# A change to a kernel

A Trainium2 kernel in Tile. Each change is traced through the code before it is run; then its result is given, and at the end why.

## The inputs

From the reference program:

~~~python
D_MODEL = 1024
BATCH = 1
SEQ = 256
DEPTH = 2
DEC_BATCH = 1
DEC_SEQ = 32
PAST_LEN = 128
CHUNK = 64
N_META = 16
QBLOCK = 128
MLA_HEADS = 4
MLA_Q_LORA = 256
MLA_KV_LORA = 128
MLA_NOPE = 64
MLA_ROPE = 32
MLA_V = 64
ROPE_THETA = 10000.0
SB_HEADS = 4
SB_DH = 64
DIFF_HEADS = 4
DIFF_DQK = 32
DIFF_DV = 64
DSA_HEADS = 4
DSA_DH = 64
IDX_HEADS = 8
IDX_DIM = 32
DSA_TOPK = 256
N_BRANCH = 4
BR_W = 256
D_FF = 4 * D_MODEL
T5_BUCKETS = 32
T5_MAX_DIST = 128
LN_EPS = 1e-5
RMS_EPS = 1e-6
NEG_INF = -1e30
DN_ALPHA = (2 * DEPTH) ** 0.25
DN_BETA = (8 * DEPTH) ** -0.25
IN_SIZES = (MLA_Q_LORA, MLA_KV_LORA, MLA_ROPE,
            SB_HEADS * SB_DH, SB_HEADS * SB_DH, SB_HEADS * SB_DH,
            DIFF_HEADS * 2 * DIFF_DQK, DIFF_HEADS * 2 * DIFF_DQK, DIFF_HEADS * DIFF_DV,
            DSA_HEADS * DSA_DH, DSA_HEADS * DSA_DH, DSA_HEADS * DSA_DH,
            IDX_HEADS * IDX_DIM, IDX_DIM, IDX_HEADS,
            N_BRANCH * D_MODEL)
D_IN = int(sum(IN_SIZES))
~~~

The reference program's inputs, by name, type and shape:

~~~text
x_prompt: float32 [1, 256, 1024]
x_sample: float32 [1, 32, 1024]
cache_mla_kv: float32 [2, 1, 128, 128]
cache_mla_pe: float32 [2, 1, 128, 32]
cache_sb_k: float32 [2, 1, 128, 4, 64]
cache_sb_v: float32 [2, 1, 128, 4, 64]
cache_diff_k: float32 [2, 1, 128, 4, 2, 32]
cache_diff_v: float32 [2, 1, 128, 4, 64]
cache_dsa_k: float32 [2, 1, 128, 4, 64]
cache_dsa_v: float32 [2, 1, 128, 4, 64]
cache_dsa_kidx: float32 [2, 1, 128, 32]
meta: float32 [16, 1024]
ln_in_g: float32 [1024]
ln_in_b: float32 [1024]
w_in: float32 [2, 1024, 7112]
mla_qnorm_g: float32 [2, 256]
mla_w_uq: float32 [2, 256, 384]
mla_kvnorm_g: float32 [2, 128]
mla_w_uk: float32 [2, 128, 4, 64]
mla_w_uv: float32 [2, 128, 4, 64]
diff_lambda: float32 [2, 4, 32]
diff_subln_g: float32 [2, 64]
rel_bias: float32 [32, 8]
w_br: float32 [2, 4, 256, 1024]
w_out: float32 [2, 1024, 1024]
ln1_g: float32 [2, 1024]
ln1_b: float32 [2, 1024]
w_ff1: float32 [2, 1024, 4096]
b_ff1: float32 [2, 4096]
w_ff2: float32 [2, 4096, 1024]
b_ff2: float32 [2, 1024]
ln2_g: float32 [2, 1024]
ln2_b: float32 [2, 1024]
~~~

## The kernel

This version passes the check below. Parts that the changes do not touch are left out, as marked.

~~~python
import math
from contextlib import ExitStack
import numpy as np
import concourse.bass as bass
import concourse.tile as tile
from concourse import mybir
from concourse._compat import with_exitstack
F32 = mybir.dt.float32
F32R = mybir.dt.float32r
BF16 = mybir.dt.bfloat16
AF = mybir.ActivationFunctionType
OP = mybir.AluOpType
AX = mybir.AxisListType
PSUM = bass.MemoryType.PSUM
L = 2
D = 1024
KT = 8
NM, NP, NS, NPAST = 16, 256, 32, 128
TP = NM + NP
T = TP + NS
KW = TP + NPAST + NS
ALPHA = (2 * L) ** 0.25
RMS_EPS, LN_EPS = 1e-6, 1e-5
NEG = -1e30
TOPK_P, TOPK_S = 64, (NPAST + NS) // 4
RL = 335
RP = RL + 64
CG = [(16 + 64 * c, 80 + 64 * c) for c in range(4)]
PLACE = [0, 1, 3, 2]
C_ID, C_DUP64, C_DUP32, C_BLK, C_CS, C_SEL = 0, 128, 256, 384, 512, 512
C_N = C_CS + 304
P_LN = 16
P_QN, P_KVN, P_SUB, P_L1G, P_L1B, P_F1B, P_F2B, P_L2G, P_L2B, P_N = 0, 2, 3, 4, 12, 20, 52, 60, 68, 76
BLK = {}
# ... lines 35 to 38 left out
NCH = sum(v[1] for v in BLK.values())
OUTS = {'y': (D, T), 'ckv': (L, 128, T), 'kpe': (L, 32, T), 'sbk': (L, 256, T), 'sbv': (L, T, 256),
        'dfk': (L, 256, T), 'dfv': (L, T, 256), 'dsk': (L, 256, T), 'dsv': (L, T, 256), 'ki': (L, 32, T)}
@with_exitstack
def trunk(ctx: ExitStack, tc, I, O):
    nc = tc.nc
    PE, ACT, DVE, POOL, SP = nc.tensor, nc.scalar, nc.vector, nc.gpsimd, nc.sync
    ep = lambda *a, **k: ctx.enter_context(tc.tile_pool(*a, **k))
# ... lines 47 to 52 left out
    def bank2(name):
        return ps.tile([128, 2, 512], F32, name=name, tag="at", bufs=2)
    def bank(name):
        return ps.tile([128, 512], F32, name=name, tag="mm", bufs=4)
    def a_tile(shape, name, dt=F32):
        return sb.tile(shape, dt, name=name, tag="a", bufs=8)
    def g_tile(shape, name, dt=F32):
        return sb.tile(shape, dt, name=name, tag="g", bufs=8)
    def o_tile(shape, name, dt=F32):
        return sb.tile(shape, dt, name=name, tag="o", bufs=4)
    def e_tile(shape, name, dt=F32):
        return sb.tile(shape, dt, name=name, tag="e", bufs=7)
    def s_tile(shape, name):
        return sb.tile(shape, F32, name=name, tag="s", bufs=12)
    def behind(inst, first):
        if first is not None:
            tc.add_manual_dep(inst.ins, first.ins.name, mybir.DependencyInfo(
                mybir.DependencyClass.NoSync, mybir.DependencyReason.DATA), reason="issue order")
        return inst
    vec = cst.tile([128, P_LN + L * P_N], F32, name="vec")
    con = cst.tile([128, C_N], F32, name="con")
# ... lines 74 to 78 left out
    CS = con[:, C_CS:C_CS + T]
    ones = cst.tile([128, 128], F32, name="ones")
    trir = cst.tile([128, 128], F32R, name="trir")
    DVE.memset(ones, 1.0 / D)
    nones = cst.tile([128, 128], F32R, name="nones")
    DVE.tensor_scalar(nones, ones, -1.0 * D, None, op0=OP.mult)
    negb = cst.tile([128, 512], BF16, name="negb")
    identb = cst.tile([128, 128], BF16, name="identb")
    dupb = cst.tile([128, 128], BF16, name="dupb")
    xh = cst.tile([128, KT, T + 2], F32R, name="xh")
    xl = cst.tile([128, KT, T + 2], F32R, name="xl")
    PT0 = cst.tile([128, 4, TP], F32, name="PT0")
    PT1 = cst.tile([128, 4, 192], F32, name="PT1")
    PT2 = cst.tile([128, 4, 96], F32, name="PT2")
    PTP = cst.tile([128, 4, 32], F32, name="PTP")
    dscr = dr.tile([2, 2, 128, RP + 1], F32, name="dscr")
    bias_c = [[cst.tile([128, 2, w], F32, name=f"bc{b}{c}") for c, (_, w) in enumerate(CG)] for b in range(2)]
    bias_s = [cst.tile([128, NPAST + NS], F32, name=f"bs{b}") for b in range(2)]
    bias_m = [cst.tile([128, NM], F32, name=f"bm{b}") for b in range(2)]
    tabs = {}
    def table(b):
        tab = tabs[b] = g_tile([128, 2, RL], "tab")
        p = bank2("tabp")
        for j in range(2):
            for half in range(2):
                h = 4 * b + PLACE[2 * j + half]
                PE.matmul(p[64 * half:64 * half + 64, j, :RL], rb[:, RL + h:RL + h + 1].to_broadcast([32, 64]),
                          rb[:, 0:RL], start=True, stop=True)
        DVE.tensor_copy(tab, p[:, :, :RL])
    def setup_lane():
        yield
        SP.dma_start(con, I['con'])
        yield
        negf, tri = e_tile([128, 512], "negf"), e_tile([128, 128], "tri")
        SP.dma_start(tri, I['tri'])
        SP.dma_start(negf, I['neg'])
# ... lines 115 to 118 left out
        for b in (1, 0):
# ... lines 120 to 126 left out
            for c in (3, 2, 1, 0):
                q0, w = CG[c]
                SP.dma_start(bias_c[b][c], bass.AP(tensor=dscr.tensor, offset=base + 64 + 271 - q0,
                                                   ap=[[RP, 128], [128 * (RP + 1), 2], [1, w]]))
            for t, w, k in ((bias_s[b], NPAST + NS, 271 - NPAST), (bias_m[b], NM, 271)):
                for j in range(2):
                    SP.dma_start(t[64 * j:64 * j + 64], bass.AP(
# ... lines 134 to 138 left out
        def __init__(self, l, name, i, mm, after=None, now=False, pre=None, mid=None, lo=DVE, hold=0, lag=1, one=None):
            self.l, self.c, self.mm, self.after, self.pre, self.mid = l, BLK[name][0] + i, mm, after, pre, mid
            self.lo, self.hold, self.lag, self.one, self.n = lo, hold, 0 if now else lag, one, 0
    def load(st):
        st.raw = wp.tile([128, 1024], F32, name="raw", tag="raw", bufs=4)
        SP.dma_start(st.raw, I['w'][st.l, st.c])
    def split(st):
        st.hi = wp.tile([128, 1024], F32R, name="whi", tag="whi", bufs=3)
        exp, last = Norm.chain
        Norm.chain = (None, None)
        behind(ACT.activation(st.hi, st.raw, AF.Copy), exp)
        st.lo_t = wp.tile([128, 1024], F32R, name="wlo", tag="wlo", bufs=3)
        behind(st.lo.tensor_tensor(st.lo_t, st.raw, st.hi.bitcast(F32), OP.subtract), last if st.lo is DVE else None)
    def mm3(out, st, wcol, mh, ml, start, stop):
        PE.matmul(out, st.hi[:, wcol], mh, start=start, stop=False)
        PE.matmul(out, st.hi[:, wcol], ml, start=False, stop=False)
        PE.matmul(out, st.lo_t[:, wcol], mh, start=False, stop=stop)
    def rsqrt(v, n, out=None):
        y = out if out is not None else e_tile([128, T], "y")[:, :n]
        ACT.activation(y, v, AF.Ln)
        rsqrt.exp = ACT.activation(y, y, AF.Exp, scale=-0.5)
        DVE.scalar_tensor_tensor(v, v, -0.5, y, op0=OP.mult, op1=OP.mult)
        DVE.tensor_tensor(v, v, y, OP.mult)
        rsqrt.last = DVE.scalar_tensor_tensor(y, v, 1.5, y, op0=OP.add, op1=OP.mult)
        return y
    class Norm:
        chain = (None, None)
        def __init__(self, r, c0, g, b):
            self.r, self.c0, self.g, self.b = r, c0, g, b
            t = g_tile([128, 2, T], "nsum")
            self.s = [t[:, i] for i in range(2)]
        def rk(self, kt):
            return self.r[kt // 4][:, kt % 4, self.c0:T]
        def part(self, kt, eng, operand=True):
            if operand:
                self.operand_of(kt)
            self.sums(kt, eng, eng)
        def operand_of(self, kt):
            c0, g, r = self.c0, vec[:, self.g + kt:self.g + kt + 1], self.rk(kt)
            if kt == 0:
                for a, sign in ((0, -1.0), (1, 1.0)):
                    gb, h = vec[:, self.g + 8 * a:self.g + 8 * a + 8], xh[:, :, T + a]
                    ACT.activation(h, gb, AF.Copy, scale=sign)
                    DVE.scalar_tensor_tensor(xl[:, :, T + a], gb, sign, h.bitcast(F32), op0=OP.mult, op1=OP.subtract)
            ACT.activation(xh[:, kt, c0:T], r, AF.Copy, scale=g)
            DVE.scalar_tensor_tensor(xl[:, kt, c0:T], r, g, xh[:, kt, c0:T].bitcast(F32),
                                     op0=OP.mult, op1=OP.subtract)
        def sums(self, kt, e2, e1):
            r = self.rk(kt)
            s1, s2 = (s[:, self.c0:] for s in self.s)
            if kt == 0:
                ACT.activation(s2, r, AF.Square)
                e1.tensor_copy(s1, r)
            else:
                sq = e_tile([128, T], "sq")[:, self.c0:]
                ACT.activation(sq, r, AF.Square)
                Norm.last_sum = e1.tensor_tensor(s1, s1, r, OP.add)
                e2.tensor_tensor(s2, s2, sq, OP.add)
        def sums_early(self, kt):
            r, s1 = self.rk(kt), self.s[0]
            if kt == 0:
                self.sq, self.p = [], bank2("st")
            sq = self.s[1] if kt == 4 else e_tile([128, T], "sq")
            ACT.activation(sq, r, AF.Square)
            self.sq.append(sq)
# ... lines 204 to 209 left out
        def square_sum(self, kt):
            PE.matmul(self.p[:, 1, :T], ones, self.sq[kt], start=kt == 0, stop=kt == 4, skip_group_check=True)
        def stats(self):
# ... lines 213 to 216 left out
            else:
                p = bank2("st")
                for i in range(2):
                    PE.matmul(p[:, i, c0:T], ones, self.s[i][:, c0:], start=True, stop=True)
            self.mu, self.rs = (s[:, c0:] for s in self.s)
            v, mm = (e_tile([128, T], k)[:, c0:] for k in ("v", "mm"))
            ACT.activation(mm, p[:, 0, c0:T], AF.Square)
            ACT.activation(self.mu, p[:, 0, c0:T], AF.Copy)
# ... lines 225 to 228 left out
        def center(self, kt, eng):
            i = eng.tensor_tensor(self.rk(kt), self.rk(kt), self.mu, OP.subtract)
            if eng is DVE:
                behind(i, self.last_u)
            return i
        def scale(self, kt, eng):
            eng.tensor_tensor(self.rk(kt), self.rk(kt), self.rs, OP.mult)
        def gain(self, kt):
            DVE.scalar_tensor_tensor(self.rk(kt), self.rk(kt), vec[:, self.g + kt:self.g + kt + 1], self.rs,
                                     op0=OP.mult, op1=OP.mult)
        def operand(self, kt):
            b, h = vec[:, self.b + kt:self.b + kt + 1], xh[:, kt, self.c0:T]
            ACT.activation(h, self.rk(kt), AF.Identity, bias=b)
            DVE.scalar_tensor_tensor(xl[:, kt, self.c0:T], self.rk(kt), b, h.bitcast(F32),
                                     op0=OP.add, op1=OP.subtract)
        def fold(self, p, a, scale=1.0, bias=None):
            c0 = self.c0
            gb = s_tile([128, 2], "gb")
            if bias is None:
                DVE.tensor_scalar(gb[:, 1:2], p[:, T + 1:T + 2], scale, None, op0=OP.mult)
            else:
                DVE.tensor_tensor(gb[:, 1:2], p[:, T + 1:T + 2], bias, OP.add)
            u = e_tile([128, T], "u")
            self.last_u = behind(DVE.scalar_tensor_tensor(u[:, a:], self.mu[:, a - c0:], p[:, T:T + 1], p[:, a:T],
                                                          op0=OP.mult, op1=OP.add), self.last)
            return u, gb[:, 1:2]
    norm = [None]
    def layer(l):
# ... lines 257 to 260 left out
        R = {}
        done = set()
        lock = [None]
        def add(*a, **k):
            steps.append(Step(l, *a, **k))
            return steps[-1]
        def feat(name, i, after, width, fold=False, **k):
            box = {}
            def one(st, kt, k):
                if st.n == 0:
                    box['p'] = bank("fp")
                w = slice(c0 if width == 'q' else 0, T + 2 if fold else T)
                PE.matmul(box['p'][:, w], (st.lo_t if k == 2 else st.hi)[:, 128 * kt:128 * kt + 128],
                          (xl if k == 1 else xh)[:, kt, w], start=st.n == 0, stop=st.n == 3 * KT - 1)
                st.n += 1
            def mm(st, half):
                for kt in range(4 * half, 4 * half + 4):
                    for k in range(3):
                        one(st, kt, k)
            k['one'] = one
            return add(name, i, mm, lambda st: after(box['p']), **k)
        def q_after(dst, scale, nrm):
            def after(p):
                if nrm is None:
                    ACT.activation(dst()[:, c0:T], p[:, c0:T], AF.Copy, scale=scale)
                else:
                    u, b = nrm.fold(p, c0, scale)
                    DVE.tensor_tensor(u[:, c0:], u[:, c0:], nrm.rs[:, c0 - nrm.c0:], OP.mult)
                    ACT.activation(dst()[:, c0:T], u[:, c0:], AF.Identity, scale=scale, bias=b)
            return after
        def k_after(t, j, out_name, past):
            def after(p):
                k = t()
                ACT.activation(k[:, j, 0:TP], p[:, 0:TP], AF.Copy)
                DVE.tensor_copy(k[:, j, TP + NPAST:KW], p[:, TP:T])
                o = O[out_name][l].rearrange("(j p) t -> p j t", p=128)
                SP.dma_start(o[:, j, 0:TP], k[:, j, 0:TP])
                SP.dma_start(o[:, j, TP:T], k[:, j, TP + NPAST:KW])
            return after
        def v_steps(blk, key, **kw):
            def after(i):
                def f(p):
                    t = R[key, i] = sb.tile([128, T], F32, name="vf", tag="vf", bufs=1)
                    ACT.activation(t, p[:, 0:T], AF.Copy)
                    done.add((key, i))
                return f
            for i in range(2):
                feat(blk, i, after(i), 'k', **kw)
# ... lines 309 to 329 left out
        GROUPS = [3, 2, 1, 0, 's'] + (['m'] if l == 0 else [])
        hr = lambda h: slice(64 * (h % 2), 64 * (h % 2) + 64)
        def scores(g, qf, kf, sel=None):
            p = bank2("sc")
            if g in ('s', 'm'):
                q0, k0, w = (TP, TP, NPAST + NS) if g == 's' else (0, 0, NM)
                for h in range(4):
                    o = 32 * PLACE[h]
                    PE.matmul(p[o:o + 32, 0, :w], qf(h, slice(q0, q0 + 32)), kf(h, slice(k0, k0 + w)),
                              start=True, stop=True)
                return p[:, 0:1, :w], w
            q0, w = CG[g]
            if sel is not None:
                r = slice(64 * (g % 2), 64 * (g % 2) + 64)
                for j in range(2):
                    PE.matmul(p[:, j, :w], dupb[r], sel[r, :w], start=True, stop=False, skip_group_check=True)
            for h in range(4):
                j, o = h // 2, 64 * (PLACE[h] % 2)
                PE.matmul(p[o:o + 64, j, :w], qf(h, slice(q0, q0 + 64)), kf(h, slice(0, w)),
                          start=sel is None, stop=True, skip_group_check=True)
            return p[:, :, :w], w
        def softmax(src, n, w):
            mx = s_tile([128, 2], "mx")
            DVE.tensor_reduce(mx[:, :n], src, axis=AX.X, op=OP.max, negate=True)
            sm = s_tile([128, 2], "sm")
            e = e_tile([128, 2, w], "e")
            for j in range(n):
                ACT.activation(e[:, j], src[:, j], AF.Exp, bias=mx[:, j:j + 1], accum_out=sm[:, j:j + 1])
            rc = s_tile([128, 2], "rc")
            DVE.reciprocal(rc[:, :n], sm[:, :n])
            for j in range(n):
                DVE.tensor_scalar(e[:, j], e[:, j], rc[:, j:j + 1], None, op0=OP.mult)
            return e
        def put_pt(g, e, w):
            p = bank("tp")
            def turn(c, j, k0, kn):
                off = 0 if kn > 64 or k0 == 0 else 64
                PE.transpose(p[0:off + kn, c:c + 128], e[:, j, k0 - off:k0 + kn], ident)
                return p[off:off + kn]
# ... lines 369 to 373 left out
            if g == 'm':
                PE.matmul(p[0:16, 0:128], e[:, 0, 0:16], ident, start=True, stop=True)
                DVE.tensor_copy(PT0[0:16, :, 0:16], p[0:16, 0:128].rearrange("k (h q) -> k h q", h=4)[:, :, 0:16])
                return
            q0 = CG[g][0]
            tiles = [(PT0, 0, 0, min(w, 128))]
            if w > 128:
# ... lines 381 to 383 left out
            for t in (tiles[:2], tiles[2:]):
                if t and t[0][0] is PT2:
                    yield
                    p = bank("tp")
                rows = [[turn(256 * i + 128 * j, j, k0, kn) for j in range(2)][0]
                        for i, (_, _, k0, kn) in enumerate(t)]
                for i, (pt, qoff, k0, kn) in enumerate(t):
                    dst = pt[0:kn, :, q0 - qoff:q0 - qoff + 64]
                    src = rows[i][:, 256 * i:256 * i + 256].rearrange("k (h q) -> k h q", h=4)
                    if i == 0:
                        ACT.activation(dst, src, AF.Copy)
                    else:
                        DVE.tensor_copy(dst, src)
        def pipeline(units, front, lag=2):
            q = []
            for u in units:
                q.append(front(u))
                if len(q) > lag:
                    a = q.pop(0)
                    if a:
                        yield from put_pt(*a)
                yield
            for a in q:
                if a:
                    yield from put_pt(*a)
                yield
        def av_pt(vt):
            return lambda h: [(vt[:, 0, 64 * h:64 * h + 64], PT0[:, PLACE[h], c0:TP], c0, TP),
                              (vt[:, 1, 64 * h:64 * h + 64], PT1[:, PLACE[h]], 80, TP),
                              (vt[:, 2, 64 * h:64 * h + 64], PT2[:, PLACE[h]], 208, T),
                              (vt[:, 3, 64 * h:64 * h + 64], PTP[:, PLACE[h]], TP, T)]
        def av_pair(p, j, terms):
            tt = [terms(2 * j), terms(2 * j + 1)]
            n = len(tt[0])
            for i in range(n):
                for half in range(2):
                    vv, pp, a, b = tt[half][i]
                    PE.matmul(p[64 * half:64 * half + 64, j, a:b], vv, pp, start=i == 0, stop=True,
                              skip_group_check=True)
        def av(terms):
            po = bank2("av")
            for j in range(2):
                av_pair(po, j, terms)
            return po
        def o_put(key, src):
            o = R[key] = o_tile([128, 2, 2, T], key, F32R)
            ACT.activation(o[:, 0, :, c0:], src, AF.Copy)
            DVE.tensor_tensor(o[:, 1, :, c0:], src, o[:, 0, :, c0:].bitcast(F32), OP.subtract)
            done.add(key)
        def need(*keys):
            while not all(k in done for k in keys):
                yield
        def take(name):
            while lock[0] is not None:
                yield
            lock[0] = name
        def rope(p, scale, a, out):
            DVE.scalar_tensor_tensor(out, p[64:96, a:T], scale, CS[64:96, a:], op0=OP.mult, op1=OP.mult)
            t = e_tile([128, T], "t2")[64:96, a:]
            DVE.scalar_tensor_tensor(t, p[96:128, a:T], scale, CS[96:128, a:], op0=OP.mult, op1=OP.mult)
            POOL.tensor_tensor(out, out, t, OP.add)
        def misc_after(p):
# ... lines 446 to 453 left out
            SP.dma_start(O['ki'][l][:, TP:T], kiT[0:32, TP + NPAST:KW])
            wiT = R['wiT'] = e_tile([128, T], "wiT")
            DVE.tensor_copy(wiT[32:64], p[32:64, 0:T])
            R['SEL'] = g_tile([128, 864 + T], "SEL")
            KPE = R['KPE'] = R['SEL'][:, 864:]
# ... lines 459 to 461 left out
        def lane_d():
# ... lines 463 to 468 left out
            for c in range(4):
                r = 64 * (c % 2)
                PE.matmul(pw[r:r + 64, 8 * (c // 2):8 * (c // 2) + 8], wiT[32:64, CG[c][0]:CG[c][0] + 64],
                          con[32:64, C_SEL:C_SEL + 8], start=True, stop=True)
            for qd in range(4):
                PE.matmul(pw[32 * qd:32 * qd + 32, 16:18], wiT[32:64, TP:T],
                          con[32:64, C_SEL + 8 + 2 * qd:C_SEL + 10 + 2 * qd], start=True, stop=True)
            WI = sb.tile([128, 18], F32, name="WI", tag="WI", bufs=1)
            DVE.tensor_copy(WI, pw[:, 0:18])
            WB = CG[3][1]
            sels = {'s': R['SEL'][:, 0:NPAST + NS]}
            for b in range(2):
                w = CG[2 * b + 1][1]
                sels[b] = R['SEL'][:, 160 + 160 * b:160 + 160 * b + (w + 1) // 2].bitcast(BF16)
            rounds = []
            def run_rounds(n):
                for f in rounds[:n]:
                    f()
                del rounds[:n]
            def index(b, part, acc, w):
                p = bank2("ix")
                if b == 's':
                    for s in range(2):
# ... lines 492 to 495 left out
                else:
                    for half in range(2):
                        for s in range(2):
                            h = 2 * part + s
                            r, q0 = 32 * (h % 4), CG[2 * b + (half + s) % 2][0]
                            o = 64 * ((half + s) % 2)
                            PE.matmul(p[o:o + 64, s, :w], DQ[r:r + 32, 2 + h // 4, q0:q0 + 64],
                                      kiT[r:r + 32, 0:w], start=True, stop=True)
                    cols = [8 * b + 4 * s + part for s in range(2)]
                rl = e_tile([128, 2, w], "rl")
                ACT.activation(rl, p[:, :, :w], AF.Relu)
                for s in range(2):
# ... lines 508 to 512 left out
            def select(b, acc, w):
                wk = [sb.tile([128, WB], F32, name="wk", tag="wk", bufs=1)[:, :w], acc]
# ... lines 515 to 518 left out
                else:
                    DVE.memset(acc[0:64, CG[2 * b][1]:w], -1e38)
                n = (TOPK_S if b == 's' else TOPK_P) // 8
                def rnd(i):
                    def f():
                        src, dst = wk[1 - i % 2], wk[i % 2]
                        m8 = s_tile([128, 8], "m8")
                        DVE.max(m8, src)
                        DVE.match_replace(dst, in_to_replace=m8, in_values=src, imm_value=-3e38)
                        if i == n - 1:
                            DVE.tensor_scalar(sels[b], dst, -1e38, NEG, op0=OP.is_gt, op1=OP.mult)
                    return f
                rounds.extend(rnd(i) for i in range(n))
            for b in (1, 0, 's'):
                w = NPAST + NS if b == 's' else CG[2 * b + 1][1]
                acc = sb.tile([128, WB], F32, name="acc", tag="acc", bufs=1)[:, :w]
                for part in range(1 if b == 's' else 4):
                    index(b, part, acc, w)
                    yield
                if b == 's':
                    yield
                select(b, acc, w)
                for _ in range(3):
                    run_rounds(3)
                    yield
            while rounds:
                run_rounds(3)
                yield
            yield from need('DK')
            yield from take('D')
            def front(g):
                src, w = scores(g, lambda h, c: DQ[hr(h), h // 2, c], lambda h, c: R['DK'][hr(h), h // 2, c],
                                None if g in ('s', 'm') else sels[g // 2])
                n = src.shape[1]
                s = e_tile([128, 2, w], "s")
                if g == 'm':
                    DVE.tensor_tensor(s[:, 0], src[:, 0], bias_m[1], OP.add)
                elif g == 's':
                    POOL.tensor_tensor(s[:, 0], bias_s[1], sels['s'], OP.add)
                    DVE.tensor_tensor(s[:, 0], src[:, 0], s[:, 0], OP.add)
                else:
                    DVE.tensor_tensor(s, src, bias_c[1][g], OP.add)
                return g, softmax(s[:, :n], n, w), w
            yield from pipeline(GROUPS, front)
            yield from need('VD')
            po = av(av_pt(R['VD']))
            lock[0] = None
            o_put('oD', po[:, :, c0:T])
        lam_init = 0.8 - 0.6 * math.exp(-0.3 * l)
        def lane_c():
            yield from need('CQ')
            yield
            lt = e_tile([128, 2, 32], "lt")
            lv = e_tile([128, 2, 2, 32], "lv")
            SP.dma_start(lv, I['lam'][l].rearrange("(o a b) c -> o a b c", o=1, a=2).to_broadcast([128, 2, 2, 32]))
            yield
            yield
            DVE.tensor_tensor(lt, lv[:, :, 0], lv[:, :, 1], OP.mult)
            lam = sb.tile([128, 4], F32, name="lam", tag="lam", bufs=1)
            DVE.tensor_reduce(lam[:, 0:2], lt, axis=AX.X, op=OP.add)
            ACT.activation(lam[:, 0:2], lam[:, 0:2], AF.Exp)
            DVE.tensor_tensor(lam[:, 2:3], lam[:, 1:2], lam[:, 0:1], OP.subtract)
            DVE.tensor_scalar(lam[:, 2:3], lam[:, 2:3], -lam_init, None, op0=OP.add)
            DVE.tensor_scalar(lam[:, 3:4], pcol(P_SUB), 1.0 - lam_init, None, op0=OP.mult)
            yield from need('CK', 'CQ')
            yield from take('C')
            CQ, CK = R['CQ'], R['CK']
            cur = {}
            def rows(src, bias, w, out):
                s = e_tile([128, 2, w], "s")
                DVE.tensor_tensor(s, src, bias[:, None, :].to_broadcast([128, 2, w]), OP.add)
                mx = s_tile([128, 2], "mx")
                DVE.tensor_reduce(mx, s, axis=AX.X, op=OP.max, negate=True)
                sm = s_tile([128, 2], "sm")
                for i in range(2):
                    ACT.activation(s[:, i], s[:, i], AF.Exp, bias=mx[:, i:i + 1], accum_out=sm[:, i:i + 1])
                rc = s_tile([128, 2], "rc2")
                DVE.reciprocal(rc, sm)
                DVE.tensor_tensor(rc[:, 1:2], rc[:, 1:2], lam[:, 2:3], OP.mult)
                DVE.tensor_scalar(s[:, 0], s[:, 0], rc[:, 0:1], None, op0=OP.mult)
                DVE.scalar_tensor_tensor(out, s[:, 1], rc[:, 1:2], s[:, 0], op0=OP.mult, op1=OP.add)
            def front(u):
                g, j = u
                p = bank2("sc")
                if g in ('s', 'm'):
                    q0, k0, w = (TP, TP, NPAST + NS) if g == 's' else (0, 0, NM)
                    for h in range(4):
                        for i in range(2):
                            r, o = 64 * (h % 2) + 32 * i, 32 * PLACE[h]
                            PE.matmul(p[o:o + 32, i, :w], CQ[r:r + 32, h // 2, q0:q0 + 32],
                                      CK[r:r + 32, h // 2, k0:k0 + w], start=True, stop=True)
                    bias = bias_s[0] if g == 's' else bias_m[0]
                else:
                    q0, w = CG[g]
                    for i in range(2):
                        for half in range(2):
                            r, o = 64 * half + 32 * i, 64 * (PLACE[2 * j + half] % 2)
                            PE.matmul(p[o:o + 64, i, :w], CQ[r:r + 32, j, q0:q0 + 64],
                                      CK[r:r + 32, j, 0:w], start=True, stop=True)
                    bias = bias_c[0][g][:, j]
                if j == 0:
                    cur['e'] = e_tile([128, 2, w], "e")
                rows(p[:, :, :w], bias, w, cur['e'][:, j])
                if g in ('s', 'm') or j == 1:
                    return g, cur['e'], w
            units = [(g, j) for g in GROUPS for j in range(1 if g in ('s', 'm') else 2)]
            yield from pipeline(units, front)
            yield from need('VC')
            po = av(av_pt(R['VC']))
            lock[0] = None
            oc = o_tile([128, 2, T], "oc")[:, :, c0:]
            DVE.tensor_copy(oc, po[:, :, c0:T])
            sqs = []
            for j in range(2):
                sq = e_tile([128, T], "sqc")
                ACT.activation(sq[:, c0:], po[:, j, c0:T], AF.Square)
                sqs.append(sq)
            yield
            pr = bank2("rms")
            for j in range(2):
                PE.matmul(pr[:, j, c0:T], blk64, sqs[j][:, c0:], start=True, stop=True)
            for j in range(2):
                v = e_tile([128, T], "v")[:, c0:]
                DVE.tensor_scalar(v, pr[:, j, c0:T], RMS_EPS, None, op0=OP.add)
                rs = rsqrt(v, T - c0)
                DVE.scalar_tensor_tensor(oc[:, j], oc[:, j], lam[:, 3:4], rs, op0=OP.mult, op1=OP.mult)
            yield
            o_put('oC', oc)
        def lane_b():
            yield from need('BK', 'BQ')
            BQ, BK = R['BQ'], R['BK']
            PIECES = ((0, 0, 128, 0, TP, 0), (0, 128, 128, 128, TP, 272), (0, 240, 32, 240, TP, 416),
                      (32, TP + NPAST, 32, TP, T, 448), (0, TP, 128, TP, T, 480))
            aw = []
            for j in range(2):
                pz = bank2("z")
                tt = []
                hi = o_tile([128, 2, 512], "thi", F32R)
                for half in range(2):
                    PE.matmul(pz[:, half], identb, negb, start=True, stop=True, skip_group_check=True)
                for p0, k0, kn, qa, qb, o0 in PIECES:
                    for half in range(2):
                        r = slice(64 * half, 64 * half + 64)
                        PE.matmul(pz[p0:p0 + kn, half, o0:o0 + qb - qa], BK[r, j, k0:k0 + kn], BQ[r, j, qa:qb],
                                  start=False, stop=True, skip_group_check=True)
                for half in range(2):
                    z = pz[:, half]
                    t = e_tile([128, 512], "t")
                    ACT.activation(t, z, AF.Abs)
                    ACT.activation(t, t, AF.Exp, scale=-1.0)
                    ACT.activation(t, t, AF.Ln, bias=1.0)
                    DVE.scalar_tensor_tensor(t, z, 0.0, t, op0=OP.max, op1=OP.add)
                    th, tl = hi[:, half], sb.tile([128, 512], F32R, name="tl", tag="tl", bufs=2)
                    ACT.activation(th, t, AF.Copy)
                    DVE.tensor_tensor(tl, t, th.bitcast(F32), OP.subtract)
                    tt.append((th, tl))
# ... lines 675 to 699 left out
        def ckv_after(p):
            R['lat'] = g_tile([128, 4, T], "lat")
            t = R['ckr'] = R['lat'][:, 0]
            ACT.activation(t, p[:, 0:T], AF.Copy)
            sq = R['cks'] = R['lat'][:, 1]
            ACT.activation(sq, p[:, 0:T], AF.Square)
            done.add('ackv')
        def cq_after(j):
            def after(p):
                if j == 0:
                    R['cq'] = g_tile([128, 2, T], "cq")
                    R['cqs'] = [None, None]
                ACT.activation(R['cq'][:, j, c0:], p[:, c0:T], AF.Copy)
                sq = R['cqs'][j] = R['lat'][:, 2 + j]
                ACT.activation(sq[:, c0:], p[:, c0:T], AF.Square)
                if j == 1:
                    POOL.tensor_tensor(sq[:, c0:], sq[:, c0:], R['cqs'][0][:, c0:], OP.add)
                    done.add('acq')
            return after
        def lane_a0():
# ... lines 720 to 726 left out
            PE.matmul(pr[:, 0:T], ones, R['cks'], start=True, stop=True)
            v = e_tile([128, T], "v")
            DVE.tensor_scalar(v, pr[:, 0:T], 8.0, RMS_EPS, op0=OP.mult, op1=OP.add)
            rs = rsqrt(v, T)
# ... lines 731 to 739 left out
            PE.matmul(pr[:, c0:T], ones, R['cqs'][1][:, c0:], start=True, stop=True)
            v = e_tile([128, T], "v")[:, c0:]
            DVE.tensor_scalar(v, pr[:, c0:T], 4.0, RMS_EPS, op0=OP.mult, op1=OP.add)
            rs = rsqrt(v, T - c0)
# ... lines 744 to 752 left out
            KA = R['KA'] = [a_tile([96, 2, KW], f"KA{i}") for i in range(2)]
# ... lines 754 to 767 left out
            POOL.memset(vt[64:128, 2], 0.0)
            p = bank2("va")
            for k0, p0, kn, i in ((0, 0, 128, 0), (128, 0, 128, 1), (240, 0, 32, 2), (TP + NPAST, 32, 32, 2),
                                  (TP, 0, 128, 3)):
# ... lines 772 to 777 left out
        def lane_a():
            yield from need('QA', 'VA')
            yield from take('A')
            QA, KA, vt = R['QA'], R['KA'], R['VA']
            def front(g):
                src, w = scores(g, lambda h, c: QA[:, h, c], lambda h, c: KA[h // 2][:, h % 2, c])
                return g, softmax(src, src.shape[1], w), w
            yield from pipeline(GROUPS, front)
            po = av(av_pt(vt))
            lock[0] = None
            o_put('oA', po[:, :, c0:T])
        def uq_mm(st, half):
            assert 'cqr' in done
            if half == 0:
                R['QA'] = a_tile([96, 4, T], "QA")
            cqr, QA, sc = R['cqr'], R['QA'], 96.0 ** -0.5
            for h in (0, 1) if half == 0 else (2, 3):
                p = bank("uq")
                for k in range(2):
                    mm3(p[:, c0:T], st, slice(512 * k + 128 * h, 512 * k + 128 * h + 128),
                        cqr[:, 0, k, c0:], cqr[:, 1, k, c0:], k == 0, k == 1)
                ACT.activation(QA[0:64, h, c0:], p[0:64, c0:T], AF.Copy, scale=sc)
                rope(p, sc, c0, QA[64:96, h, c0:])
            if half == 1:
                done.add('QA')
        def d_pre():
            R['DQ'] = a_tile([128, 4, T], "DQ")
            qq = a_tile([128, 4, T], "CBQ")
            R['CQ'], R['BQ'] = qq[:, 0:2], qq[:, 2:4]
        def mark(f, key):
            def after(p):
                f(p)
                done.add(key)
            return after
# ... lines 812 to 814 left out
        def apply1():
            for kt in range(8):
                nm.center(kt, DVE)
        def apply2():
            for kt in range(8):
                nm.gain(kt)
        feat('dq', 0, q_after(qcol('DQ', 0), 0.125, nm), 'q', fold=True, pre=apply1)
        feat('dq', 1, q_after(qcol('DQ', 1), 0.125, nm), 'q', fold=True, pre=apply2)
        feat('cq', 0, q_after(qcol('CQ', 0), 32.0 ** -0.5, nm), 'q', fold=True)
        feat('cq', 1, mark(q_after(qcol('CQ', 1), 32.0 ** -0.5, nm), 'CQ'), 'q', fold=True)
        feat('bq', 0, q_after(qcol('BQ', 0), 0.125, nm), 'q', fold=True)
        feat('bq', 1, mark(q_after(qcol('BQ', 1), 0.125, nm), 'BQ'), 'q', fold=True)
        def misc_pre():
            for kt in range(8):
                nm.operand(kt)
            if c0:
                POOL.memset(R['BQ'][:, :, 0:c0], 0.0)
            R['kiT'] = sb.tile([128, KW], F32, name="kiT", tag="ki", bufs=1)
            SP.dma_start(R['kiT'][:, TP:TP + NPAST], I['pki'][l])
            R['DK'] = a_tile([128, 2, KW], "DK")
            SP.dma_start(R['DK'][:, :, TP:TP + NPAST], I['pk'][l, 0])
# ... lines 836 to 838 left out
        def ck_pre():
            R['CK'] = a_tile([128, 2, KW], "CK")
            SP.dma_start(R['CK'][:, :, TP:TP + NPAST], I['pk'][l, 2])
# ... lines 842 to 845 left out
        def bk_pre():
            R['BK'] = a_tile([128, 2, KW], "BK")
            SP.dma_start(R['BK'][:, :, TP:TP + NPAST], I['pk'][l, 1])
# ... lines 849 to 852 left out
        def gate_step(n, d, **k):
            def after(p):
                if d % 4 == 0:
                    gates[n, d // 4] = g_tile([128, 4, T], "gt")
                t = gates[n, d // 4][:, :, c0:]
                DVE.tensor_scalar(t[:, d % 4], p[:, c0:T], -80.0, None, op0=OP.max)
                if d % 2:
                    h = t[:, d % 4 - 1:d % 4 + 1]
                    ACT.activation(h, h, AF.Exp, scale=-1.0)
                    ACT.activation(h, h, AF.Ln, bias=1.0)
                    ACT.activation(h, h, AF.Exp, scale=-1.0)
                if d % 4 == 3:
                    done.add(('g', n, d // 4))
# ... lines 866 to 921 left out
            def mm(st, half):
                if half == 0:
                    box['p'] = bank("op")
                if d == 0 and half == 0:
                    R['r'] = [a_tile([128, 4, T], "r") for _ in range(2)]
                    n1['n'] = Norm(R['r'], c0, pv + P_L1G, pv + P_L1B)
                for kt in range(4 * half, 4 * half + 4):
                    mm3(box['p'][:, c0:T], st, slice(128 * kt, 128 * kt + 128), R['mh', kt // 4][:, kt % 4, c0:],
                        R['ml', kt // 4][:, kt % 4, c0:], kt == 0, kt == KT - 1)
            def after(st):
                n = n1['n']
                r = n.rk(d)
                DVE.scalar_tensor_tensor(r, xl[:, d, c0:T].bitcast(F32), ALPHA, box['p'][:, c0:T],
                                         op0=OP.mult, op1=OP.add)
                DVE.scalar_tensor_tensor(r, xh[:, d, c0:T].bitcast(F32), ALPHA, r, op0=OP.mult, op1=OP.add)
                n.part(d, DVE if d == 7 else POOL)
# ... lines 938 to 941 left out
        def ff1_step(f):
            box = {}
            def mm(st, half):
                if half == 0:
                    box['p'] = bank("f1")
                    if f == 0:
                        R['ht'] = {}
                    if f % 4 == 0:
                        al = o_tile if f < 8 else a_tile if f < 20 else g_tile
                        for part in range(2):
                            R['ht'][f // 4, part] = al([128, 4, T], "ht", F32R)
                for kt in range(4 * half, 4 * half + 4):
                    mm3(box['p'][:, c0:T + 2], st, slice(128 * kt, 128 * kt + 128), xh[:, kt, c0:], xl[:, kt, c0:],
                        kt == 0, kt == KT - 1)
            def after(st):
                n = n1['n']
                u, b = n.fold(box['p'], c0, bias=pcol(P_F1B + f))
                u = u[:, c0:]
                times = POOL.tensor_tensor(u, u, n.rs, OP.mult)
                def rest():
                    ACT.activation(u, u, AF.Relu, bias=b)
                    ACT.activation(u, u, AF.Square)
                    ACT.activation(hh(0, f), u, AF.Copy)
                    DVE.tensor_tensor(hh(1, f), u, hh(0, f).bitcast(F32), OP.subtract)
# ... lines 966 to 972 left out
            def mid():
                if f == 1:
                    n1['n'].stats()
            def pre():
                if f == 3:
                    ag = R['ag'] = sb.tile([128, 2, 8], F32, name="ag", tag="ag", bufs=1)
                    DVE.tensor_scalar(ag[:, 0], vec[:, pv + P_L1G:pv + P_L1G + 8], ALPHA, None, op0=OP.mult)
                    DVE.scalar_tensor_tensor(ag[:, 1], vec[:, pv + P_L1B:pv + P_L1B + 8], ALPHA,
                                             vec[:, pv + P_F2B:pv + P_F2B + 8], op0=OP.mult, op1=OP.add)
# ... lines 982 to 984 left out
        def ff2_step(d, cidx):
            def mm(st, half):
                if half == 0 and cidx == 0:
                    R['p2'] = bank("f2")
                    if d == 0:
                        last = l + 1 == L
                        n1['m'] = Norm(R['r'], c0, pv + P_L2G, pv + P_L2B)
                        norm[0] = n1['m']
                for i in range(4 * half, 4 * half + 4):
                    f = 8 * cidx + i
                    mm3(R['p2'][:, c0:T], st, slice(128 * i, 128 * i + 128), hh(0, f), hh(1, f), f == 0, f == 31)
                if half == 1 and cidx == 3:
                    R['pp', d] = R['p2']
            def after(st):
                m = n1['m']
                DVE.tensor_tensor(m.rk(d), m.rk(d), R['pp', d][:, c0:T], OP.add)
                if d == 7 and l + 1 == L:
                    m.sq = e_tile([128, T], "sq")[:, c0:]
                    ACT.activation(m.sq, m.rk(7), AF.Square)
                else:
                    m.part(d, DVE if d == 7 else POOL, operand=l + 1 < L)
# ... lines 1006 to 1011 left out
    def chain(*gens):
        for g in gens:
            yield from g
            yield
    warm = bank("warm")
    for _ in range(10):
# ... lines 1018 to 1025 left out
        def __init__(self, l):
            self.l = l
        def __getattr__(self, k):
            return getattr(late[self.l], k)
# ... lines 1030 to 1037 left out
    def load_x(kt, eng):
        eng.dma_start(r0[kt // 4][:, kt % 4], xr[:, kt])
    def load_half(st, h, eng):
        if h == 0:
            st.raw = wp.tile([128, 1024], F32, name="raw", tag="raw", bufs=4)
        c = slice(512 * h, 512 * h + 512)
        eng.dma_start(st.raw[:, c], I['w'][st.l, st.c, :, c])
    def split_half(st, h):
        if h == 0:
            st.hi = wp.tile([128, 1024], F32R, name="whi", tag="whi", bufs=3)
            st.lo_t = wp.tile([128, 1024], F32R, name="wlo", tag="wlo", bufs=3)
        c = slice(512 * h, 512 * h + 512)
        ACT.activation(st.hi[:, c], st.raw[:, c], AF.Copy)
        DVE.tensor_tensor(st.lo_t[:, c], st.raw[:, c], st.hi[:, c].bitcast(F32), OP.subtract)
    A, B = queue[:2]
    START = [0, (A, 0), 1, 2, (B, 0), 3, (A, 1), 4, 5, (B, 1), 6, 7]
# ... lines 1054 to 1056 left out
    for n, a in enumerate(START):
        eng = ACT if a in (1, 3, 5) or a == (A, 0) else SP
        if isinstance(a, int):
            load_x(a, eng)
# ... lines 1061 to 1079 left out
    for st in (A, B):
        for kt in range(8):
            for k in range(3):
                order.append((max(t_of[kt], t_of[st, kt // 4]) + (0, 0.3, 0.3)[k], st is B, kt, k, st))
    for kt in range(5):
        order.append((t_of[kt] + 4 if kt < 4 else 99, 2, kt, 0, None))
    order.sort(key=lambda o: o[:4])
    def start(st, half):
        if half == 1:
            for _, _, kt, k, s in order:
                if s:
                    s.one(s, kt, k)
                else:
                    n0.square_sum(kt)
            n0.stats()
    A.mm, B.mm = (lambda st, half: None), start
    active.append(setup_lane())
    def by_block(a, b, half):
        for kt in range(4 * half, 4 * half + 4):
            for st in (a, b):
                for k in range(3):
                    st.one(st, kt, k)
    prev, pending, held = None, [], []
    for i, st in enumerate(queue):
# ... lines 1104 to 1112 left out
        def lane(k):
            for g in active[k::2]:
                try:
                    next(g)
                except StopIteration:
                    dead.append(g)
        dead = []
        if st.pre:
            st.pre()
        both = prev is not None and prev.hold == 2
        lane(0)
        if both:
# ... lines 1125 to 1156 left out
    n, ALL = T - m.c0, range(8)
    p = bank2("st")
    ct = bank2("ct")
    by_pe = [1, 2, 3, 4, 5, 6]
    cen = {1: ct[:, 0, :n], 2: ct[:, 1, :n]}
# ... lines 1162 to 1166 left out
        PE.matmul(cen[kt], ident, m.rk(kt), start=True, stop=False, skip_group_check=True)
    mu, m.rs = (s[:, m.c0:] for s in m.s)
    v, mm = (e_tile([128, T], k)[:, m.c0:] for k in ("v", "mm"))
    ACT.activation(mm, p[:, 0, :n], AF.Square)
    first = DVE.scalar_tensor_tensor(v, p[:, 1, :n], LN_EPS, mm, op0=OP.add, op1=OP.subtract)
# ... lines 1172 to 1176 left out
        PE.matmul(cen[kt], ident, mu, start=False, stop=True, skip_group_check=True)
# ... lines 1178 to 1182 left out
    for kt in (1, 2, 0, 3, 4, 7, 5, 6):
        g, b = (vec[:, o + kt:o + kt + 1] for o in (m.g, m.b))
        (POOL if kt in (0, 7) else DVE).tensor_tensor(m.rk(kt), cen[kt], m.rs, OP.mult)
        ACT.activation(m.rk(kt), m.rk(kt), AF.Identity, scale=g, bias=b)
        (ACT if kt == 6 else SP).dma_start(yo[:, kt, NM:], m.rk(kt))
def _t5_bucket(rel):
    n = np.abs(rel)
    nf = np.maximum(n, 1).astype(np.float32)
    large = 8 + (np.log(nf / np.float32(8)) / np.float32(math.log(16.0)) * np.float32(8)).astype(np.int32)
    return np.where(rel > 0, 16, 0) + np.where(n < 8, n, np.minimum(large, 15))
def _consts():
# ... lines 1194 to 1214 left out
    neg[:, 480:512] = 0.0
    for p0, pn, k0, q0, q1, o0 in ((0, 128, 0, 0, TP, 0), (0, 112, 128, 128, TP, 272), (0, 32, 240, 240, TP, 416),
                                   (32, 32, TP, TP, T, 448)):
        k, q = k0 + np.arange(pn)[:, None], np.arange(q0, q1)[None]
        neg[p0:p0 + pn, o0:o0 + q1 - q0] = np.where(k < q, 0.0, NEG)
    tri = np.where(i[:, None] >= i[None], -1.0, 0.0)
    return c, neg, tri, oh
def _layout(inp):
# ... lines 1223 to 1231 left out
    W = np.zeros((L, NCH, 128, 1024), np.float32)
    def put(name, i, blk):
        W[:, BLK[name][0] + i] = blk
    def feat(a):
        return a.reshape(L, 8, 128, 128).transpose(0, 2, 1, 3).reshape(L, 128, 1024)
# ... lines 1237 to 1278 left out
def _unpack(r):
    y = r['y'].T
    tr = lambda n: r[n].transpose(0, 2, 1)
    rows = {'ckv': tr('ckv'), 'kpe': tr('kpe'), 'sbk': tr('sbk'), 'sbv': r['sbv'], 'dfk': tr('dfk'),
            'dfv': r['dfv'], 'dsk': tr('dsk'), 'dsv': r['dsv'], 'ki': tr('ki')}
    shp = {'ckv': (128,), 'kpe': (32,), 'sbk': (4, 64), 'sbv': (4, 64), 'dfk': (4, 2, 32), 'dfv': (4, 64),
           'dsk': (4, 64), 'dsv': (4, 64), 'ki': (32,)}
    out = [y[NM:TP][None], y[TP:][None]]
    for a, b in ((0, TP), (TP, T)):
        for n in ('ckv', 'kpe', 'sbk', 'sbv', 'dfk', 'dfv', 'dsk', 'dsv', 'ki'):
            out.append(rows[n][:, a:b].reshape((L, 1, b - a) + shp[n]))
    return tuple(np.ascontiguousarray(o) for o in out)
def kernel(**inputs):
    import concourse.bacc as bacc
    from concourse.bass_utils import run_bass_kernel_spmd
    arrays = _layout(inputs)
    nc = bacc.Bacc("TRN2", target_bir_lowering=False, num_devices=1)
    I = {k: nc.dram_tensor("in_" + k, v.shape, F32, kind="ExternalInput").ap() for k, v in arrays.items()}
    O = {k: nc.dram_tensor("out_" + k, s, F32, kind="ExternalOutput").ap() for k, s in OUTS.items()}
    with tile.TileContext(nc, schedule_with_timeline_sim=True) as tc:
        trunk(tc, I, O)
    r = run_bass_kernel_spmd(nc, [{"in_" + k: v for k, v in arrays.items()}], core_ids=[0])
    return _unpack({k: r.results[0]["out_" + k] for k in OUTS})
~~~

## The check

Each version is built for the chip and then run in the instruction-level simulator with its race detector on. The run must end, and the outputs must be finite and agree with the reference within bounds. A version can fail by a data race, a semaphore race, a deadlock, NaN or inf, wrong values, a read of memory that it has not written, or a refusal by the build. The simulator fills memory that was never written with NaN and refuses most reads of bytes that still belong to an earlier tile. Tile gives a tile its slot at its first write; tiles of one tag take their slots in the order in which the code first writes them, while other ready work may be reordered; a deadlock over slots is found when the kernel is built.

## Change 1, to the kernel above

~~~diff
--- before.py
+++ after.py
@@ -583,7 +583,6 @@
             yield from need('CK', 'CQ')
             yield from take('C')
             CQ, CK = R['CQ'], R['CK']
-            cur = {}
             def rows(src, bias, w, out):
                 s = e_tile([128, 2, w], "s")
                 DVE.tensor_tensor(s, src, bias[:, None, :].to_broadcast([128, 2, w]), OP.add)
@@ -597,31 +596,35 @@
                 DVE.tensor_tensor(rc[:, 1:2], rc[:, 1:2], lam[:, 2:3], OP.mult)
                 DVE.tensor_scalar(s[:, 0], s[:, 0], rc[:, 0:1], None, op0=OP.mult)
                 DVE.scalar_tensor_tensor(out, s[:, 1], rc[:, 1:2], s[:, 0], op0=OP.mult, op1=OP.add)
-            def front(u):
-                g, j = u
-                p = bank2("sc")
+            def front(g):
+                if g is None:
+                    return None
                 if g in ('s', 'm'):
+                    p = bank2("sc")
                     q0, k0, w = (TP, TP, NPAST + NS) if g == 's' else (0, 0, NM)
                     for h in range(4):
                         for i in range(2):
                             r, o = 64 * (h % 2) + 32 * i, 32 * PLACE[h]
                             PE.matmul(p[o:o + 32, i, :w], CQ[r:r + 32, h // 2, q0:q0 + 32],
                                       CK[r:r + 32, h // 2, k0:k0 + w], start=True, stop=True)
-                    bias = bias_s[0] if g == 's' else bias_m[0]
-                else:
-                    q0, w = CG[g]
+                    e = e_tile([128, 2, w], "e")
+                    rows(p[:, :, :w], bias_s[0] if g == 's' else bias_m[0], w, e[:, 0])
+                    return g, e, w
+                q0, w = CG[g]
+                pj = [bank2("sc")[:, :, :w] for _ in range(2)]
+                for j in range(2):
                     for i in range(2):
                         for half in range(2):
                             r, o = 64 * half + 32 * i, 64 * (PLACE[2 * j + half] % 2)
-                            PE.matmul(p[o:o + 64, i, :w], CQ[r:r + 32, j, q0:q0 + 64],
+                            PE.matmul(pj[j][o:o + 64, i], CQ[r:r + 32, j, q0:q0 + 64],
                                       CK[r:r + 32, j, 0:w], start=True, stop=True)
-                    bias = bias_c[0][g][:, j]
-                if j == 0:
-                    cur['e'] = e_tile([128, 2, w], "e")
-                rows(p[:, :, :w], bias, w, cur['e'][:, j])
-                if g in ('s', 'm') or j == 1:
-                    return g, cur['e'], w
-            units = [(g, j) for g in GROUPS for j in range(1 if g in ('s', 'm') else 2)]
+                e = e_tile([128, 2, w], "e")
+                for j in range(2):
+                    rows(pj[j], bias_c[0][g][:, j], w, e[:, j])
+                return g, e, w
+            units = []
+            for g in GROUPS:
+                units += [g] if g in ('s', 'm') else [g, None]
             yield from pipeline(units, front)
             yield from need('VC')
             po = av(av_pt(R['VC']))
~~~

### Trace

1. The diff has two hunks, both in `lane_c`.
- Hunk 1 removes `cur = {}`, a Python dict with no instruction behind it.
- Hunk 2 makes `front` take a whole group. For `'s'` and `'m'` it takes one `bank2("sc")` (tag "at", bufs=2) and one `e` (tag "e", bufs=7). For groups 3..0 it takes two "at" tiles `pj`, issues eight matmuls, then takes one `e` and calls `rows` twice. `units` gains a `None` after each numbered group. No explicit semaphore is touched.

2. Units. In layer 0 the old list was (3,0),(3,1),(2,0),(2,1),(1,0),(1,1),(0,0),(0,1),(s,0),(m,0). The new list is 3,None,2,None,1,None,0,None,s,m. Both have ten entries; layer 1 has nine in both. `front(None)` returns `None`, and `pipeline` skips it with `if a:`. `cur` has no other use in the printed lines of `lane_c`.

3. Pipeline by hand, lag=2.
- u0: front(3), q=[3]. u1: q=[3,N].
- u2: front(2), pop 3, `put_pt(3)`. u3: pop N.
- u4: front(1), `put_pt(2)`. u6: front(0), `put_pt(1)`.
- u7: q=[0,N,N] is not reached. After u6 q=[N,0]; u7 appends N and pops N, leaving [0,N].
- u8: front(s), `put_pt(0)`. u9: front(m), pop N.
- The tail loop runs `put_pt(s)` and `put_pt(m)`.

The `put_pt` order is 3,2,1,0,s,m as before. Each numbered group is put one unit earlier than before, but always after both `rows` calls of its own front. The number of yields is the same in total. `PT0`..`PTP` stay under `take('C')`.

4. Indices. `CG` is (16,80),(80,144),(144,208),(208,272). For g=3, w=272, so `pj[j]` is [128,2,272] and `pj[j][o:o + 64, i]` is [64,272] in bank i of the tile. That is 1088 bytes of a 2048-byte bank. With PLACE=[0,1,3,2], j=0 gives o=0,64 and j=1 gives o=64,0. Both halves of both banks are written with `start=True, stop=True`. `rows` therefore reads only written elements, and j selects `CQ`, `CK`, `bias_c[0][g][:, j]` and `e[:, j]` as before. The values are unchanged.

5. Row tiles. The Trainium skill, PSUM — Partial Sum Buffer, says two TensorE writes from different row tiles of one tiling mode collide in one bank × quadrant. The four matmuls of one j run as follows:
- i=0: r=0 and r=64 write bank 0, partitions o and 64−o.
- i=1: r=32 and r=96 write bank 1.

Within a bank the two row tiles write disjoint quadrant pairs. The new neighbour pair is the last matmul of j=0 (r=96, bank 1 of `pj[0]`) and the first of j=1 (r=0, bank 0 of `pj[1]`). These are two live tiles with separate banks, so they do not collide. VectorE reads `pj[0]` while TensorE writes `pj[1]`, again in other banks.

6. "at" slots. Does holding both slots at once close a cycle? `pj[0]` is released by the first instruction of `rows`, `DVE.tensor_tensor(s, src, bias..., OP.add)`, which needs an "e" slot for `s`. `pj[1]` needs a free "at" slot, likely that of the "at" tile two before it. No yield lies inside `front`, so that tile was first written earlier in code. The question is whether another lane holds an "at" tile across a yield with readers traced later.
- `lane_d`: `p = bank2("ix")` is read by the Relu in the same `index` call. `po` goes to `o_put` without a yield.
- `lane_a`: its fronts are excluded by the lock.
- `lane_b`: the printed lines show no yield between `pz` and its printed readers.
- `table` and `Norm.stats` consume their tiles at once.

7. Suppose a later-traced reader does hold one slot across front(g). Then `pj[1]` waits for the release of `pj[0]`. That release needs only the four j=0 matmuls and the add in `rows`, all of which do not depend on `pj[1]`. TensorE would wait, but the wait ends once `s` has a slot. With one free slot the change therefore degrades to the old behaviour, in which (g,0) and (g,1) used one slot in turn. A new cycle needs the slot for `s` to depend on the j=1 matmuls.

8. "e" tag, order of first writes. The `tile()` order is now `e`, s0, s1. The first writes are s0 (the add), `e` (the final `scalar_tensor_tensor` into `e[:, 0]`), then s1. The old code had the same order, `e` being first written inside `rows` for j=0. s0 is dead after that final instruction, and s1 after its own.

9. Peak count in lane C. At front(2), e(3) is still live, because `put_pt(3)` follows. s0 and e(2) are added, then s1: at most four of seven slots, three if s0 has been released. In the old code e(3), e(2) and one `s` were live at (2,1), which is also three. At u8 the live tiles are e(0), s and e(s). At u9 they are e(s), s and e(m), where the old code still held e(0) as well. e(g) now spans units 2k to 2k+2, against 2k to 2k+3 before, so its life is shorter. The requirement on the tag does not grow.

10. The release of e(3) needs the transposes in `put_pt(3)`, traced after the matmuls of front(2). Does s0(2) need that slot? Only if the other lanes hold the remaining six, and the old code at (2,0) and (2,1) had the same exposure, with `put_pt(3)` traced later still. Nothing in `rows` for j=0 waits on `pj[1]`. The interleaving with other lanes shifts by one yield, but lane C's demand at each point is no more than three slots.

11. "s" tag (bufs=12). Each `rows` takes `mx`, `sm` and `rc2`. Two calls in a row take six, all read within `rows`. Tile shapes and bufs are unchanged, so SBUF and PSUM totals do not move. "mm" use in `put_pt` is unchanged apart from moving one unit earlier; its `p` is read before the inner `yield`.

12. Engines. The operands are as before: a VectorE add with one PSUM input and one SBUF broadcast, and ScalarE Exp on SBUF. No GpSimd access to PSUM is added. No instruction block is removed, so no wait goes with one.

13. Left out: the rest of `lane_b` (including any later use of `pz`), parts of `put_pt`, `lane_a0`, `lane_v` and the driving loop.

14. Weighing. Values, bounds, written regions and bank use hold (steps 4, 5). The riskiest new access is the first write of `pj[1]`, which asks for the second "at" slot before any reader of `pj[0]` is traced. It is closed by `DVE.tensor_tensor(s, src, bias[:, None, :].to_broadcast([128, 2, w]), OP.add)`, which frees `pj[0]` without needing `pj[1]`. A slot deadlock through a lane holding "at" or "e" slots in unprinted lines is the residual risk. The printed lines show no such cycle, so the version is expected to pass.

Verdict before the run: it passes the check (chance of passing: 80 in 100).

### Result

The version passed the check. It also gave the right result on a Trainium2 chip.

## Why change 1 passed

A near version failed with a data race:

~~~text
PsumBankConflict: PSUM bank conflict (core 0): PE WRITE(sc_995) and the earlier PE WRITE(sc_995) both use PSUM bank 6, partitions 64-95, and nothing orders them: the earlier instruction is PE instruction #448 and engine PE is only synchronized with PE instructions through #415. PSUM collision: two Tensor Engine matmuls from different row tiles (stationary operands at SBUF partitions 64 and 0, tiling mode 32x64) write the same PSUM bank quadrant (partitions 64-127 and 64-127) without ordering. The PE array runs different row tiles of one tiling mode concurrently; on trn2 this is NRT error 1004 (PSUM_COLLISION) at 4 or more fp32 columns per matmul and silently wrong sums at 1-2 columns.
[cut]
~~~

From that version to this one:

~~~diff
--- before.py
+++ after.py
@@ -612,9 +612,5 @@
                     return g, e, w
                 q0, w = CG[g]
-                if 2 * w > 512:
-                    pj = [bank2("sc")[:, :, :w] for _ in range(2)]
-                else:
-                    p = bank2("sc")
-                    pj = [p[:, :, w * j:w * j + w] for j in range(2)]
+                pj = [bank2("sc")[:, :, :w] for _ in range(2)]
                 for j in range(2):
                     for i in range(2):
~~~

The weak place is the eight score matmuls of one group, now issued back to back. The rule comes from the Trainium skill, PSUM — Partial Sum Buffer, and the message agrees with it: TensorE writes from different row tiles of one tiling mode must not share a bank × quadrant unordered.

With `PLACE = [0, 1, 3, 2]`, `o` is 0, 64 for j=0 and 64, 0 for j=1. At i=0, (j=0, half=1) has r=64 and writes partitions 64-127. (j=1, half=0) has r=0 and writes the same partitions.

The near version put both j into one tile whenever `2 * w > 512` failed: `pj = [p[:, :, w * j:w * j + w] for j in range(2)]`. The columns were disjoint, but the bank was the same. That fits the message: both writes in `sc_995`, stationary operands at partitions 64 and 0, mode 32x64, output 64-127. The group is likely g=2 (w=208, 416 ≤ 512), the first to take that branch; g=3 gives 544.

`pj = [bank2("sc")[:, :, :w] for _ in range(2)]` gives each j its own tile, so each bank takes two matmuls on disjoint halves. The original kernel was protected by one `bank2("sc")` per (g, j). Taking two "at" tiles in one `front` closes no cycle, since the add in `rows` releases `pj[0]` without depending on `pj[1]`.

The trace in hindsight. Step 5 decided it: "two live tiles with separate banks". Across the two j it tested only the neighbour pair (r=96, r=0); the pair that failed in the near version (r=64, r=0, both i=0) has two matmuls between them, and the same line closes it. Step 14 ranked the second "at" slot as the main risk, not the bank.

Step 6 rested on left-out lines of `lane_b` and `stats`, and on a guess about which slot `pj[1]` receives. Step 9 counted lane C alone, and step 10 rested on the other lanes' "e" demand in left-out lines. The pass settles the slot deadlock doubt of step 14 for both tags.

To carry over. When row-tiled matmuls of several units are merged into one burst, list stationary partition, bank and output partitions for every matmul, not only for neighbours. Two different row tiles of one tiling mode may not write one bank × quadrant unordered, even at disjoint columns.
